# A change to a kernel

A Trainium2 kernel in raw Bass. Each change is traced through the code before it is run; then its result is given, and at the end why.

## The inputs

From the reference program:

~~~python
D_MODEL = 1024
BATCH = 1
SEQ = 256
DEPTH = 1
HEAD_DIM = D_MODEL // 16
N_FOX_HEADS = 8
N_MOBA_HEADS = 8
FOX_WIDTH = N_FOX_HEADS * HEAD_DIM
MOBA_WIDTH = N_MOBA_HEADS * HEAD_DIM
IN_COLS = 3 * FOX_WIDTH + N_FOX_HEADS + 3 * MOBA_WIDTH + 2 * D_MODEL
Q_BLOCK = 128
MOBA_BLOCK = 256
MOBA_TOPK = 3
MOBA_Q_CHUNK = 32
PEER_HEADS = 8
PEER_N_KEYS = 128
PEER_N_EXPERTS = PEER_N_KEYS * PEER_N_KEYS
PEER_TOPK = 16
PEER_QUERY_DIM = 256
PEER_HALF = PEER_QUERY_DIM // 2
PEER_TOKEN_CHUNK = 128
EPS = 1e-6
NEG = -1e30
kernel_name = "hybrid_fox_moba_peer_adaln_block"
_drawn_inputs = setup_inputs
def setup_inputs(seed: int = 0) -> dict:
    key = jax.random.key(seed)
    ks = jax.random.split(key, 20)
    D = D_MODEL
    nrm = lambda k, shape, s: jax.random.normal(k, shape, jnp.float32) * s
    return {
        "x": nrm(ks[0], (BATCH, SEQ, D), 1.0),
        "c": nrm(ks[1], (BATCH, D), 1.0),
        "w_ada": nrm(ks[2], (DEPTH, D, 6 * D), D ** -0.5),
        "b_ada": nrm(ks[3], (DEPTH, 6 * D), 0.02),
        "norm1_g": 1.0 + nrm(ks[4], (DEPTH, D), 0.05),
        "w_in": nrm(ks[5], (DEPTH, D, IN_COLS), D ** -0.5),
        "b_fgate": jnp.linspace(1.0, 4.0, N_FOX_HEADS, dtype=jnp.float32)[None, :] + nrm(ks[6], (DEPTH, N_FOX_HEADS), 0.1),
        "fox_q_g": 1.0 + nrm(ks[7], (DEPTH, HEAD_DIM), 0.05),
        "fox_k_g": 1.0 + nrm(ks[8], (DEPTH, HEAD_DIM), 0.05),
        "moba_q_g": 1.0 + nrm(ks[9], (DEPTH, HEAD_DIM), 0.05),
        "moba_k_g": 1.0 + nrm(ks[10], (DEPTH, HEAD_DIM), 0.05),
        "w_up_fox": nrm(ks[11], (DEPTH, FOX_WIDTH, D), FOX_WIDTH ** -0.5),
        "w_up_moba": nrm(ks[12], (DEPTH, MOBA_WIDTH, D), MOBA_WIDTH ** -0.5),
        "w_out": nrm(ks[13], (DEPTH, D, D), D ** -0.5),
        "norm2_g": 1.0 + nrm(ks[14], (DEPTH, D), 0.05),
        "w_peer_q": nrm(ks[15], (DEPTH, D, PEER_HEADS * PEER_QUERY_DIM), D ** -0.5),
        "peer_sub_keys": nrm(ks[16], (DEPTH, PEER_HEADS, 2, PEER_N_KEYS, PEER_HALF), PEER_HALF ** -0.5),
        "peer_u": nrm(ks[17], (DEPTH, PEER_N_EXPERTS, D), D ** -0.5),
        "peer_v": nrm(ks[18], (DEPTH, PEER_N_EXPERTS, D), (PEER_HEADS * PEER_TOPK) ** -0.5),
    }
def setup_inputs(seed=0):
    import zlib
    import numpy as np
    out = dict(_drawn_inputs(seed))
    spreads = {}
    factors = {'b_ada': 3.555,
     'norm1_g': 3.81,
     'fox_q_g': 8.0,
     'fox_k_g': 8.0,
     'moba_q_g': 8.0,
     'moba_k_g': 8.0,
     'norm2_g': 7.963}
    for name, (base, spread) in spreads.items():
        noise = np.random.default_rng([zlib.crc32(name.encode()), seed]).standard_normal(out[name].shape)
        drawn = base * np.exp(spread * noise) if base else spread * noise
        out[name] = jnp.asarray(drawn.astype(out[name].dtype))
    for name, factor in factors.items():
        out[name] = (out[name] * factor).astype(out[name].dtype)
    return out
~~~

## The kernel

This version passes the check below. Parts that the changes do not touch are left out, as marked.

~~~python
import math
from contextlib import ExitStack
import concourse.bass as bass
from concourse import mybir
F32 = mybir.dt.float32
F32R = mybir.dt.float32r
U32 = mybir.dt.uint32
I32 = mybir.dt.int32
ALU = mybir.AluOpType
ACT = mybir.ActivationFunctionType
AX_X = mybir.AxisListType.X
P = 128
# ... lines 13 to 15 left out
HEADS = 8
TOPK = 16
# ... lines 18 to 21 left out
NW = 4
NHI = 6
NLO = 4
# ... lines 25 to 27 left out
QA, VA, KA, QB, KB, VB = range(6)
QK = (QA, KA, QB, KB)
NZ_QKV = 6
LAG = 2
HEAD_PAIRS = HEADS // 2
LOW_ROW = 32
NZ = 10
# ... lines 35 to 49 stand in the diff
OUT_WIDTH = (256, 512)
EARLY = 8
ROWS = 2 * HEADS * TOPK
# ... lines 53 to 65 left out
def plan_buffers():
    order, waiting = [], list(BUFFERS)
    fills, last, table = {}, {}, []
# ... lines 69 to 75 left out
        last[name] = n
# ... lines 77 to 82 left out
    return [m - 1, m] if m % 2 == 1 else []
def z_order(tiles):
    items = []
# ... lines 86 to 95 stand in the diff
def query_items(t, m):
    return [("qp", t, m)] + [("sc", t, m)] * (len(scored(t, m)) > 0)
def psum_plan(tiles):
    items = [("xT", t, h) for t in range(tiles) for h in range(2)]
    items += z_order(tiles)
    for u in range(ALL_STEPS):
        for what, i in (("S", u), ("PT", u - LAG), ("y", u - LAG - 1)):
# ... lines 103 to 124 left out
def block_kernel(nc, x, small, b_ada, b_fgate, norm2_g, ada_t, in_t, up_t, out_t, peer_t, keys_t, peer_uv, out):
    T, D = x.shape[1], x.shape[2]
    TILES = T // P
    KD = D // P
    HALF = D // 2
    NG = TILES * HEADS
    GW = HEADS * HD
    slopes = [2.0 ** (-8.0 * (h + 1) / HEADS) for h in range(HEADS)]
    plan = psum_plan(TILES)
# ... lines 134 to 145 stand in the diff
            return ctx.enter_context(nc.sbuf_tensor(name, shape, dt))
        def sem(name):
            return ctx.enter_context(nc.semaphore(name))
        ring = sb("ring", [P, NW, KD, 512])
        kz = sb("kz", [P, 2, HEAD_PAIRS, 2, T])
        v_sb = sb("v_sb", [P, TILES, 2, GW])
        with ExitStack() as first:
            def sb_first(name, shape):
                return first.enter_context(nc.sbuf_tensor(name, shape, F32R))
            hT_hi = sb_first("hT_hi", [P, KD, T])
            hT_lo = sb_first("hT_lo", [P, KD, T])
            w_hi = sb_first("w_hi", [P, NHI, 512])
            w_lo = sb_first("w_lo", [P, NLO, 512])
            sel = sb_first("sel", [P, HEADS, P])
        extra = sb("extra", [P, 2 * D])
        sc = sb("sc", [P, LISTS * P])
        tT = sb("tT", [P, TILES, KD, P])
# ... lines 163 to 170 stand in the diff
        h2 = gates[:, 0, :, :].rearrange("p a n -> p (a n)").rearrange("p (t d) -> p t d", t=TILES)
        rows = sb("rows", [P, 5, D])
        wide = rows[:, 3, :]
        score = sb("score", [P, NS, 2, T])
# ... lines 175 to 178 left out
        xn_row1 = extra[:, 0:D]
        flat = score[:, 0:2, :, :].rearrange("p i a n -> p (i a n)")
        qn = flat.rearrange("p (a n) -> p a n", n=512)
        sums_first = flat.rearrange("p (a n) -> p a n", a=2)
# ... lines 183 to 191 left out
        cols = sm[:, 0:72]
        gain = sm[:, 72:76]
        wf = sm[:, 76:140].rearrange("p (k h) -> p k h", h=HEADS)
        group_no = {(t, n): n + t * len(GROUPS[0]) for t in range(TILES) for n in range(len(GROUPS[t]))}
        silu = sb("silu", [P, KD])
        mod = sb("mod", [P, 16])
        a1 = sb("a1", [P, KD])
        bf = sb("bf", [HEADS, 1])
# ... lines 200 to 203 left out
        ident = sb("ident", [P, P])
        ones = sb("ones", [P, P])
# ... lines 206 to 212 left out
        nrm = sb("nrm", [P, 4, TILES * HEADS])
# ... lines 214 to 222 left out
        late_id = sb("late_id", [P, 2, SPLIT], I32)
        adot = mask[:, 0:2 * TOPK]
        gel = mask[:, 2 * TOPK:3 * TOPK]
# ... lines 226 to 231 stand in the diff
        ring_rows = ring[:].rearrange("p a k n -> p (a k n)").rearrange("p (s d) -> p s d", d=2 * D)
        places = {"V": v_sb[:].rearrange("p t g n -> p (t g n)"), "E": extra[:],
                  "G": gates[:, 1, :, :].rearrange("p a n -> p (a n)"),
                  "W": rows[:, 0:2, :].rearrange("p r d -> p (r d)"),
# ... lines 236 to 265 left out
        s_chunk = [sem(f"chunk_landed{n}") for n in range(NW)]
        s_peer = [sem(f"query_weights_landed{n}") for n in range(4)]
        s_keys = sem("sub_keys_landed")
        s_zero = sem("rows_zeroed")
        s_zero_f = sem("forget_rows_zeroed")
# ... lines 271 to 280 stand in the diff
        s_sigmoid = sem("gate_ready")
        s_const = sem("constants_ready")
        s_pool = sem("pool_step")
        s_dve = sem("dve_step")
# ... lines 285 to 287 left out
        s_silu = sem("silu_ready")
# ... lines 289 to 291 left out
        s_xn = sem("row_ready_for_transpose")
# ... lines 293 to 305 left out
        s_h = sem("hT_blocks_ready")
        s_h1 = sem("second_tile_hT_blocks_ready")
        s_h_hi = sem("hT_hi_ready")
        s_h_lo = sem("hT_lo_ready")
        s_turned = sem("q_or_k_turned")
        s_turned_read = sem("q_or_k_in_sbuf")
        s_w_hi = sem("weights_hi_ready")
        s_w_lo = sem("weights_lo_ready")
        s_w_used = sem("weight_block_multiplied")
# ... lines 315 to 334 left out
        def bank(key):
            if key in turned_no:
                n = turned_no[key] % 2
                return ps_y[:, n * 512:(n + 1) * 512]
            return banks[plan[key] % NB]
        def await_item(eng, key):
            if key in turned_no:
                eng.wait_ge(s_turned, turned_no[key] + 1)
            else:
                eng.wait_ge(s_item, plan[key] + 1)
        def read(ins, key):
            return ins.then_inc(s_turned_read if key in turned_no else s_bank[plan[key] % NB], 1)
        def await_read(eng, key):
            if key in turned_no:
# ... lines 349 to 356 stand in the diff
                eng.wait_ge(s_acc, m + 1)
            elif m == QA:
                await_item(eng, ("z", QA, TILES - 1))
            else:
                eng.wait_ge(s_w_lo, (m + 1) * KD - PLAIN)
# ... lines 362 to 368 stand in the diff
                eng.wait_ge(s_gate, (n - NZ_QKV + 1) * TILES)
        def await_first_use(eng, name):
            if name in "VS":
                await_item(eng, ("qp", 1, 3))
            elif name == "E":
                await_item(eng, ("qp", 1, 5))
            elif name[0] == "K":
                await_item(eng, ("qp", 1, 7))
            elif name == "G":
                await_read(eng, ("up", 1, 1, 1))
            elif name in "WX":
# ... lines 380 to 412 stand in the diff
            await_item(sp, ("S", 1, 1, HEAD_PAIRS - 1))
            sp.dma_start(x_sb[:], x[0].rearrange("(t p) d -> p t d", p=P)).then_inc(s_x, 16)
            peer_run(0, 0)
            await_item(sp, ("y", 1, 1, HEAD_PAIRS - 1))
            for r in range(2):
                peer_run(1, r)
            await_item(sp, ("up", 0, 1, 1))
# ... lines 420 to 428 left out
            for t in range(TILES):
                for h in range(2):
                    cut = slice(h * HALF, (h + 1) * HALF)
                    sp.wait_ge(s_yrow, 2 * t + h + 1)
                    sp.dma_start(out[0, t * P:(t + 1) * P, cut], x_sb[:, t, cut]).then_inc(s_stored, 16)
            sp.wait_ge(s_stored, 32 * TILES)
        @block.gpsimd
        def _(pool):
            pool.memset(ones[:], 1.0).then_inc(s_pool, 1)
            pool.memset(ident[:], 0.0).then_inc(s_pool, 1)
# ... lines 439 to 446 stand in the diff
            pool.iota(iota_i[:], pattern=[[1, TOPK]], base=0, channel_multiplier=0).then_inc(s_pool, 1)
            pool.wait_ge(s_pool, 6)
# ... lines 449 to 451 left out
            pool.affine_select(out=mask[:], in_=mask[:], compare_op=ALU.is_ge, fill=-NEG, base=P,
                               pattern=[[-1, T]], channel_multiplier=1).then_inc(s_const, 1)
            pool.affine_select(out=sel[:], in_=sel[:], compare_op=ALU.not_equal, fill=1.0, base=0,
                               pattern=[[-1, HEADS], [0, P]], channel_multiplier=1).then_inc(s_pool, 1)
# ... lines 456 to 485 left out
            for late in range(SPLIT):
                pool.indirect_dma_start(
                    v_row(ROWS - SPLIT + late), None, halves,
                    bass.IndirectOffsetOnAxis(ap=late_id[:, 1, late:late + 1], axis=0)).then_inc(s_late_v[late], 16)
        @block.vector
        def _(dve):
            steps = [0]
            def link(ins):
                steps[0] += 1
# ... lines 495 to 501 stand in the diff
                dve.wait_ge(s_root, roots[0])
                link(dve.reciprocal(r, q))
# ... lines 504 to 518 stand in the diff
                        bias = rows[:, MOD_ROW[r], h * HALF:(h + 1) * HALF]
                        link(dve.scalar_tensor_tensor(out=acc, in0=w, scalar=silu[:, 0:1], in1=bias,
                                                      op0=ALU.mult, op1=ALU.add))
                        continue
                    ins = dve.scalar_tensor_tensor(out=acc, in0=w, scalar=silu[:, k:k + 1], in1=acc,
                                                   op0=ALU.mult, op1=ALU.add)
                    if k < KD - 1:
                        link(ins)
                    else:
                        ins.then_inc(s_acc, 1)
            def low_parts(first, last):
                for j in range(first, min(last, NZ * KD)):
                    n, k = j // KD, j % KD
# ... lines 532 to 600 stand in the diff
            def forget_plus_one():
                dve.wait_ge(s_fexp, 1)
                dve.tensor_scalar(b, b, 1.0, None, ALU.add).then_inc(s_fone, 1)
            def forget_sums():
# ... lines 605 to 607 left out
                dve.tensor_tensor_scan(a, b, xs, 0.0, ALU.mult, ALU.add).then_inc(s_F, 1)
# ... lines 609 to 612 left out
            def norm_piece(c_, piece):
                first = QK.index(c_) * TILES
# ... lines 615 to 621 left out
                elif piece <= 2 * TILES:
                    t = piece - TILES - 1
                    key = ("z", c_, t)
                    if z_seen[0] >= 2:
                        pc, pt = [(a, b) for a in QK for b in range(TILES)][z_seen[0] - 2]
                        await_item(dve, ("qkT", pc, pt))
                    ins = dve.tensor_tensor(
                        qn[:, z_seen[0] % 2, :].rearrange("p (h d) -> p h d", d=HD),
                        bank(key)[:].rearrange("p (h d) -> p h d", d=HD),
                        nrm[:, 0, t * HEADS:(t + 1) * HEADS].unsqueeze(2).to_broadcast([P, HEADS, HD]), ALU.mult)
# ... lines 632 to 652 stand in the diff
                    forget_sums()
                if c_ == VB:
                    await_item(dve, "Fcol")
                    read(dve.tensor_copy(fcol[:].rearrange("p t h -> p (t h)"),
                                         bank("Fcol")[:, 0:TILES * HEADS]), "Fcol")
                    await_read(dve, "Fcol")
            def between(u):
# ... lines 660 to 662 left out
                first = ADA_LATE_FIRST * KD + sum(ADA_STEP[:u])
# ... lines 664 to 852 left out
            def finish(t):
                for h in range(2):
# ... lines 855 to 858 left out
                    cut = slice(h * HALF, (h + 1) * HALF)
# ... lines 860 to 891 left out
        def _(act):
            rooted = [0]
            def root(count):
                rooted[0] += 1
                act.wait_ge(s_var, rooted[0])
                act.activation(nrm[:, 2, 0:count], nrm[:, 0, 0:count], ACT.Sqrt).then_inc(s_root, 1)
            act.dma_start(bf[:], b_fgate.rearrange("a h -> h a")).then_inc(s_bf, 16)
            act.wait_ge(s_small, 16)
            act.activation(silu[:], cols[:, 0:KD], ACT.Sigmoid).then_inc(s_sig, 1)
            act.wait_ge(s_pool, 1)
            act.activation(root_of_one[:], ones[:, 0:1], ACT.Sqrt).then_inc(s_warm, 1)
            act.wait_ge(s_x, 16)
            for t in range(TILES):
# ... lines 905 to 939 stand in the diff
            def forget_log():
                act.wait_ge(s_fone, 1)
                act.activation(fx[0:HEADS, 1, :], f_spare, ACT.Ln).then_inc(s_fln, 1)
            def forget_high():
                act.wait_ge(s_F, 1)
                act.activation(F_parts[0:HEADS, :], fx[0:HEADS, 1, :], ACT.Copy).then_inc(s_F_hi, 1)
            qk_items = [("z", a, b) for a in QK for b in range(TILES)]
            qk = 0
            def qk_out(c_, t):
# ... lines 949 to 951 left out
                g, to = place // 2, slice(t * P, (t + 1) * P)
# ... lines 953 to 955 left out
                else:
                    act.wait_ge(s_zero_k, 1)
                    for j in range(2):
                        rows_j = slice(HD * j, HD * (j + 1))
                        ins = act.activation(kz[rows_j, g, :, j, to], turned[rows_j], ACT.Copy,
                                             scale=gain[rows_j, place:place + 1])
                read(ins, key)
            def row_out(n):
                key = ("ada", n)
                await_item(act, key)
                r, h = MOD_ROW[(n - ADA_FIRST) // 2], n % 2
# ... lines 967 to 981 stand in the diff
                        forget_log()
                    if c_ - 1 in QK and k == TILES:
                        root(TILES * HEADS)
                for t in range(TILES):
                    key = ("z", c_, t)
                    await_item(act, key)
                    if c_ in QK:
                        if qk >= 2:
                            await_read(act, qk_items[qk - 2])
                        act.activation(tmp[:, qk % 2, :], bank(key)[:], ACT.Square).then_inc(s_sq, 1)
# ... lines 992 to 999 stand in the diff
            def between(u):
                for m in gates_done(u):
                    act.wait_ge(s_gate, m + 1)
                    act.activation(gates[:, m % TILES, m // TILES, :], ps_y[:, (m % 2) * 512:(m % 2 + 1) * 512],
                                   ACT.Copy).then_inc(s_gz, 1)
# ... lines 1005 to 1151 left out
        def _(pe):
            def fill(key):
                n = plan[key]
                if n >= NB:
                    pe.wait_ge(s_bank[n % NB], n // NB)
                return banks[n % NB]
# ... lines 1158 to 1166 stand in the diff
                    ins = pe.transpose(b[:, j * P:(j + 1) * P], src, ident[:])
                done(ins)
# ... lines 1169 to 1207 stand in the diff
                for t, spot in enumerate(spots):
                    at = slice(t * P, (t + 1) * P)
                    pe.matmul(spot, hT_hi[:, k, at], hi, start=(k == 0), stop=False)
                    pe.matmul(spot, hT_lo[:, k, at], hi, start=False, stop=False)
                    ins = pe.matmul(spot, hT_hi[:, k, at], lo, start=False, stop=(k == KD - 1))
                    if k == KD - 1:
                        ins.then_inc(ready, 1)
                if k < KD - 1:
                    ins.then_inc(s_w_used, 1)
            def turn_qk(c_):
                for t in range(TILES):
                    key = ("qkT", c_, t)
                    await_read(pe, ("z", c_, t))
# ... lines 1221 to 1236 stand in the diff
                        ins = pe.transpose(b[:, t * HEADS:(t + 1) * HEADS], fx[0:HEADS, 1, t * P:(t + 1) * P],
                                           ident[0:HEADS, 0:HEADS])
                    done(ins)
                elif key[0] == "ada":
# ... lines 1241 to 1256 stand in the diff
            def gate_block(n):
                j = NZ_QKV * KD + n
# ... lines 1259 to 1270 left out
            def attention():
                for u in range(ALL_STEPS):
# ... lines 1273 to 1290 left out
                    if 0 <= u - LAG < len(ITEMS):
# ... lines 1292 to 1295 left out
                        for m in range(t + 1):
                            for j in range(2):
                                at = (2 * m + j) * P
# ... lines 1299 to 1369 left out
            def add_rows(pair):
                for n in (2 * pair, 2 * pair + 1):
# ... lines 1372 to 1375 left out
                    for h in range(2):
                        cut = slice(h * HALF, (h + 1) * HALF)
# ... lines 1378 to 1411 left out
def kernel(**inputs):
# ... lines 1413 to 1418 left out
    def columns(v):
        return v.reshape(-1, 128).T
    def tiled(w, width):
        return w.reshape(w.shape[0] // 128, 128, w.shape[1] // width, width).transpose(2, 1, 0, 3)
# ... lines 1423 to 1428 stand in the diff
    data = {
        "x": a["x"],
        "small": np.concatenate([columns(a["c"]), columns(a["norm1_g"]), columns(a["norm2_g"]), columns(a["b_ada"]),
                                 gains, w_f], axis=1),
# ... lines 1433 to 1439 stand in the diff
        "peer_t": tiled(a["w_peer_q"][0], 512),
        "keys_t": a["peer_sub_keys"][0].reshape(16, 128, 128).transpose(2, 0, 1),
        "peer_uv": np.concatenate([a["peer_u"][0], a["peer_v"][0]], axis=1),
    }
    for name in _INS:
        v = np.ascontiguousarray(data[name])
        arrays[f"in_{name}"] = v
        args.append(nc.dram_tensor(f"in_{name}", v.shape, mybir.dt.from_np(v.dtype), kind="ExternalInput").ap())
# ... lines 1448 to 1451 left out
~~~

## The check

Each version is built for the chip and then run in the instruction-level simulator with its race detector on. The run must end, and the outputs must be finite and agree with the reference within bounds. A version can fail by a data race, a semaphore race, a deadlock, NaN or inf, wrong values, a read of memory that it has not written, or a refusal by the build. The simulator fills memory that was never written with NaN and refuses most reads of bytes that still belong to an earlier tile.

## Change 1, to the kernel above

~~~diff
--- before.py
+++ after.py
@@ -35,15 +35,16 @@
 NGATE = NZ - NZ_QKV
 ADA = 12
 ADA_FIRST = 4
-ADA_PE = ((5, 6, 7), (5, 6, 7), (5, 6, 7), (3, 6, 7))
-PLAIN = 4
+PIECE_PE = ((7,), (7,), (7,), (6, 7))
+PLAIN = 8
 MOD_ROW = (0, 2, 1, 4)
-ADA_DURING = {QA: 4, KA: 5}
+ADA_DURING = {KA: ((4, 0, 8),), QB: ((5, 0, 3),), KB: ((5, 3, 6),), VB: ((5, 6, 8),)}
+ADA_ROW_AFTER = {QB: 4}
 ITEMS = [(t, g, p) for t in range(2) for g in range(2) for p in range(HEAD_PAIRS)]
 ALL_STEPS = len(ITEMS) + LAG + 1
-ADA_LATE = {3: 6, 6: 7, 10: 8, 14: 9, 16: 10}
+ADA_LATE_FIRST = 6
+ADA_LATE = {1: 5, 3: 6, 6: 7, 10: 8, 14: 9, 16: 10}
 ADA_LAST = 11
-ADA_LATE_FIRST = min(ADA_LATE.values())
 ADA_STEP = (3, 3, 3, 3, 2, 2, 2, 2, 2, 2, 2, 2, 3, 3, 3, 3, 3, 3, 2)
 GATE_STEP = (2, 2, 2, 2, 2, 3, 3, 2, 2, 1, 1, 2, 1, 1, 1, 2, 2, 1, 0)
 PAIRS = TOPK // 2
@@ -86,10 +87,8 @@
     behind = []
     for c in range(NZ_QKV):
         items += [("z", c, t) for t in range(tiles)]
-        if c - 1 in ADA_DURING:
-            items.append(("ada", ADA_DURING[c - 1]))
-        if c == QA:
-            items.append("f")
+        if c in ADA_ROW_AFTER:
+            items.append(("ada", ADA_ROW_AFTER[c]))
         if c == KB:
             items.append("Fcol")
     return items
@@ -134,12 +133,20 @@
     assert sum(GATE_STEP) == NGATE * KD and len(GATE_STEP) == ALL_STEPS
     assert sum(ADA_STEP) == (ADA - ADA_LATE_FIRST) * KD and len(ADA_STEP) == ALL_STEPS
     assert TILES == 2 and KD == 8 and GW == 512 and NG * TOPK == ROWS
-    chunks = [("ada", n) for n in range(ADA_FIRST)]
-    chunks += [("z", QA), ("z", VA), ("ada", 4), ("z", KA), ("ada", 5), ("z", QB), ("z", KB), ("z", VB)]
+    pieces = [("ada", 0), ("z", QA), ("ada", 1), ("ada", 2), ("ada", 3)]
+    slot_of = dict(zip(pieces, (3, 0, 1, 2, 3)))
+    chunks = [("z", VA), ("z", KA), ("ada", 4), ("z", QB), ("ada", 5), ("z", KB), ("z", VB)]
     chunks += [("z", 6), ("ada", 6), ("z", 7), ("ada", 7), ("z", 8), ("ada", 8), ("ada", 9), ("z", 9), ("ada", 10), ("ada", 11)]
     chunks += [("up", 0), ("up", 1), ("out", 0), ("out", 1)]
-    chunk_no = {key: n for n, key in enumerate(chunks)}
-    assert [chunk_no[key] % NW for key in (("up", 0), ("up", 1), ("out", 0), ("out", 1))] == [2, 3, 0, 1]
+    slot_of.update(zip(chunks, (1, 2, 3, 0, 1, 2, 3, 0, 1, 2, 3, 0, 1, 2, 3, 0, 1, 2, 3, 0, 1)))
+    in_slot, landings, held_by = {}, {}, {}
+    for key in pieces + chunks:
+        held_by[key] = in_slot.get(slot_of[key])
+        in_slot[slot_of[key]] = key
+    for slot in range(NW):
+        for n, key in enumerate([key for key in chunks if slot_of[key] == slot]):
+            landings[key] = n + 1
+    assert [slot_of[key] for key in (("up", 0), ("up", 1), ("out", 0), ("out", 1))] == [2, 3, 0, 1]
     table = plan_buffers()
     with ExitStack() as ctx:
         def sb(name, shape, dt=F32):
@@ -163,8 +170,6 @@
         skT = sb("skT", [P, LISTS, P])
         diag = sb("diag", [P, ND, P])
         spare = sb("spare", [P, 2 * D])
-        pads = diag[:, 0, 0:(KD + 1) * (2 * ADA_FIRST - 1)].rearrange("p (k c) -> p k c", k=KD + 1)
-        mod_rows = diag[0:ADA_FIRST, 4:8, :].rearrange("p a n -> p (a n)")
         x_sb = sb("x_sb", [P, TILES, D])
         gates = sb("gates", [P, TILES, 4, 512])
         hT = gates[:, 0, :, :].rearrange("p a n -> p (a n)").rearrange("p (k t) -> p k t", t=T)
@@ -226,6 +231,10 @@
         ew = mask[:, 3 * TOPK:4 * TOPK]
         banks = [ctx.enter_context(nc.psum_tensor(f"bank{b}", [P, 512], F32)) for b in range(NB)]
         ps_y = ctx.enter_context(nc.psum_tensor("ps_y", [P, D], F32))
+        def piece_cols(j, part):
+            at = (4 * j + part) * 4
+            return ps_y[:, at:at + 4]
+        f_ps = ps_y[0:HEADS, 512:512 + T]
         K_flat = kz[:].rearrange("p g a j t -> p (g a j t)")
         K_rows = K_flat.rearrange("p (s d) -> p s d", d=2 * D)
         K_chunk = K_flat.rearrange("p (k n) -> p k n", n=512)
@@ -271,10 +280,12 @@
         s_zero_k = sem("other_heads_rows_of_keys_zeroed")
         s_bias = sem("ada_bias_rows_loaded")
         s_acc = sem("ada_partials_ready")
-        s_ada_half = sem("first_half_of_chunk_landed")
+        s_piece = [[sem(f"modulation_piece{j}_half{h}_landed") for h in range(2)] for j in range(ADA_FIRST)]
+        s_first = [sem(f"first_chunk_part{j}_landed") for j in range(ADA_FIRST)]
         s_summed = sem("ada_partials_summed")
-        s_mod_rows = sem("first_modulation_rows_copied")
-        s_mod_cols = sem("first_modulation_columns_ready")
+        s_rstd = sem("inverse_roots_of_x_ready")
+        s_f = sem("forget_logits_ready")
+        s_f_read = sem("forget_logits_read")
         s_a1 = sem("norm1_factors_ready")
         s_gate = sem("gate_product_ready")
         s_gz = sem("gate_logits_ready")
@@ -349,8 +360,10 @@
                 eng.wait_ge(s_turned_read, turned_no[key] + 1)
             else:
                 eng.wait_ge(s_bank[plan[key] % NB], plan[key] // NB + 1)
-        def await_chunk_read(eng, n):
-            what, m = chunks[n]
+        def await_chunk(eng, key):
+            eng.wait_ge(s_chunk[slot_of[key]], 16 * landings[key])
+        def await_chunk_read(eng, key):
+            what, m = key
             if what == "ada" and m < ADA_FIRST:
                 eng.wait_ge(s_summed, m + 1)
             elif what == "ada":
@@ -362,7 +375,7 @@
         def await_block(eng, j):
             n, k = j // KD, j % KD
             if k < KD - 1:
-                eng.wait_ge(s_w_used, n * (KD - 1) + k + 1 - PLAIN)
+                eng.wait_ge(s_w_used, (n - 1) * (KD - 1) + k + 1)
             elif n < NZ_QKV:
                 await_item(eng, ("z", n, TILES - 1))
             else:
@@ -380,33 +393,41 @@
                 eng.wait_ge(s_h2, 2 * TILES)
             else:
                 await_item(eng, {"0": ("o", 1, 0), "1": ("o", 1, 1), "2": ("up", 1, 1, 0), "3": ("up", 1, 1, 1)}[name[1]])
+        def h_ready(eng, t, k):
+            if k % 4 == 3:
+                await_read(eng, ("xT", t, k // 4))
+            else:
+                eng.wait_ge((s_h, s_h1)[t], k // 4 * 3 + k % 4 + 1)
         def gates_done(u):
             return [n // KD * TILES + t for n in gate_blocks(u) if n % KD == KD - 1 for t in range(TILES)]
         block = ctx.enter_context(nc.Block())
         @block.sync
         def _(sp):
-            def chunk(n):
-                what, m = chunks[n]
-                if n >= NW:
-                    await_chunk_read(sp, n - NW)
-                dst = ring[:, n % NW, :, :]
+            def chunk(key):
+                what, m = key
+                await_chunk_read(sp, held_by[key])
+                dst = ring[:, slot_of[key], :, :]
                 src = {"ada": ada_t, "z": in_t, "up": up_t, "out": out_t}[what][m]
-                sp.dma_start(dst, src).then_inc(s_chunk[n % NW], 16)
+                sp.dma_start(dst, src).then_inc(s_chunk[slot_of[key]], 16)
             def peer_run(m, r):
                 first, last = peer_from[m][r:r + 2]
                 sp.dma_start(peer_runs[m][r], peer_t[m, :, first:last, :]).then_inc(s_peer[m], 16)
             sp.dma_start(sm[:], small).then_inc(s_small, 16)
             sp.dma_start(x_sb[:], x[0].rearrange("(t p) d -> p t d", p=P)).then_inc(s_x, 16)
-            for n in range(ADA_FIRST - 1):
-                chunk(n)
-            n, part = ADA_FIRST - 1, KD // 2
-            sp.dma_start(ring[:, n, 0:part, :], ada_t[n, :, 0:part, :]).then_inc(s_ada_half, 16)
-            sp.dma_start(ring[:, n, part:KD, :], ada_t[n, :, part:KD, :]).then_inc(s_chunk[n], 16)
+            for j in range(ADA_FIRST):
+                key = ("ada", j)
+                if held_by[key] is not None:
+                    await_chunk_read(sp, held_by[key])
+                for h in range(2):
+                    half = slice(h * KD // 2, (h + 1) * KD // 2)
+                    sp.dma_start(ring[:, slot_of[key], half, :], ada_t[j, :, half, :]).then_inc(s_piece[j][h], 16)
+                two = slice(2 * j, 2 * j + 2)
+                sp.dma_start(ring[:, slot_of["z", QA], two, :], in_t[QA, :, two, :]).then_inc(s_first[j], 16)
             sp.wait_ge(s_zero, 2)
             for r, at in zip(MOD_ROW, (2, 3, 4, 5)):
                 sp.dma_start(rows[0:1, r, :], b_ada[0:1, at * D:(at + 1) * D]).then_inc(s_bias, 16)
-            for n in range(ADA_FIRST, len(chunks)):
-                chunk(n)
+            for key in chunks:
+                chunk(key)
             await_block(sp, NZ * KD - 1)
             sp.dma_start(g2_row, norm2_g[0].partition_broadcast(P)).then_inc(s_g2, 16)
             sp.dma_start(skT[:], keys_t).then_inc(s_keys, 16)
@@ -439,8 +460,6 @@
             pool.wait_ge(s_pool, 2)
             pool.affine_select(out=ident[:], in_=ident[:], compare_op=ALU.not_equal, fill=1.0, base=0,
                                pattern=[[-1, P]], channel_multiplier=1).then_inc(s_const, 1)
-            for n in (slice(0, 3), slice(4, 5)):
-                pool.memset(rows[:, n, :], 0.0).then_inc(s_zero, 1)
             pool.memset(mask[:], 0.0).then_inc(s_pool, 1)
             pool.memset(sel[:].bitcast(F32), 0.0).then_inc(s_pool, 1)
             pool.iota(dist_i, pattern=[[-1, T]], base=P, channel_multiplier=1).then_inc(s_pool, 1)
@@ -495,7 +514,7 @@
                 ins.then_inc(s_dve, 1)
                 dve.wait_ge(s_dve, steps[0])
             roots = [0]
-            def inverse_root(n, count):
+            def inverse_root(n, count, ready=None):
                 v, r, q, m = (nrm[:, j, 0:count] for j in range(4))
                 roots[0] += 1
                 dve.tensor_scalar(v, ss[:, 0:count], 1.0 / n, EPS, ALU.mult, ALU.add).then_inc(s_var, 1)
@@ -504,15 +523,18 @@
                 link(dve.tensor_tensor(m, r, r, ALU.mult))
                 link(dve.tensor_tensor(m, m, v, ALU.mult))
                 link(dve.tensor_scalar(m, m, -0.5, 1.5, ALU.mult, ALU.add))
-                link(dve.tensor_tensor(v, r, m, ALU.mult))
+                ins = dve.tensor_tensor(v, r, m, ALU.mult)
+                if ready is None:
+                    link(ins)
+                else:
+                    ins.then_inc(ready, 1)
             def partials(first, last):
                 for j in range(first, last):
                     n, k = j // KD, j % KD
                     acc = sums[:, n % 2, :]
-                    no = chunk_no["ada", n]
-                    w = ring[:, no % NW, k, :]
+                    w = ring[:, slot_of["ada", n], k, :]
                     if k == 0:
-                        dve.wait_ge(s_chunk[no % NW], 16 * (no // NW + 1))
+                        await_chunk(dve, ("ada", n))
                         if n >= ADA_FIRST + 2:
                             await_item(dve, ("ada", n - 2))
                         r, h = (n - ADA_FIRST) // 2, n % 2
@@ -532,69 +554,68 @@
                     dve.wait_ge(s_w_hi, j + 1 - PLAIN)
                     if j >= PLAIN + NLO:
                         await_block(dve, j - NLO)
-                    w = ring[:, chunk_no["z", n] % NW, k, :]
+                    w = ring[:, slot_of["z", n], k, :]
                     dve.tensor_tensor(w_lo[:, j % NLO, :], w, w_hi[:, j % NHI, :].bitcast(F32),
                                       ALU.subtract).then_inc(s_w_lo, 1)
-            def partials_first(n):
-                acc = sums_first[:, n % 2, :]
-                dve.wait_ge(s_ada_half if n == ADA_FIRST - 1 else s_chunk[n], 16)
-                if n >= 2:
-                    dve.wait_ge(s_summed, n - 1)
-                ins = dve.tensor_scalar(acc, ring[:, n, 0, :], silu[:, 0:1], None, ALU.mult)
-                for k in range(1, KD):
-                    if k in ADA_PE[n]:
+            def piece(j, first, last):
+                acc = sums_first[:, j % 2, :]
+                for k in range(first, last):
+                    w = ring[:, slot_of["ada", j], k, :]
+                    if k == 0:
+                        dve.wait_ge(s_piece[j][0], 16)
+                        if j >= 2:
+                            dve.wait_ge(s_summed, j - 1)
+                        link(dve.tensor_scalar(acc, w, silu[:, 0:1], None, ALU.mult))
                         continue
-                    link(ins)
-                    if n == ADA_FIRST - 1 and k >= KD // 2:
-                        dve.wait_ge(s_chunk[n], 16)
-                    ins = dve.scalar_tensor_tensor(out=acc, in0=ring[:, n, k, :], scalar=silu[:, k:k + 1],
-                                                   in1=acc, op0=ALU.mult, op1=ALU.add)
-                ins.then_inc(s_acc, 1)
-            middle = slice(ADA_FIRST - 1, ADA_FIRST)
-            link(dve.memset(pads, 0.0))
-            link(dve.memset(pads[:, KD, middle], 1.0))
+                    if k == KD // 2:
+                        dve.wait_ge(s_piece[j][1], 16)
+                    ins = dve.scalar_tensor_tensor(out=acc, in0=w, scalar=silu[:, k:k + 1], in1=acc,
+                                                   op0=ALU.mult, op1=ALU.add)
+                    if k + 1 in PIECE_PE[j]:
+                        ins.then_inc(s_acc, 1)
+                    else:
+                        link(ins)
+            def h_low(n):
+                cut = slice(2 * n, 2 * n + 2)
+                dve.wait_ge(s_h_hi, n + 1)
+                dve.tensor_tensor(hT_lo[:, cut, :], hT[:, cut, :], hT_hi[:, cut, :].bitcast(F32),
+                                  ALU.subtract).then_inc(s_h_lo, 1)
+            def columns_of(base, j):
+                return base.rearrange("p (a k) -> p a k", a=2)[:, :, 2 * j:2 * j + 2]
+            for n in (slice(0, 3), slice(4, 5)):
+                dve.memset(rows[:, n, :], 0.0).then_inc(s_zero, 1)
             dve.wait_ge(s_small, 16)
             dve.wait_ge(s_sig, 1)
             dve.tensor_tensor(silu[:], silu[:], cols[:, 0:KD], ALU.mult).then_inc(s_silu, 1)
             dve.wait_ge(s_silu, 1)
-            dve.tensor_copy(pads[:, 0:KD, middle], silu[:].unsqueeze(2)).then_inc(s_silu, 1)
             for n in (0, 2):
                 link(dve.tensor_scalar(gain[:, n:n + 1], gain[:, n:n + 1], -HD ** -0.5, None, ALU.mult))
             dve.wait_ge(s_sq, TILES)
-            inverse_root(D, TILES)
-            for t in range(TILES):
-                dve.tensor_scalar(xn_row1 if t else wide, x_sb[:, t, :], nrm[:, 0, t:t + 1], None,
-                                  ALU.mult).then_inc(s_xn, 1)
-            for n in range(ADA_FIRST):
-                partials_first(n)
-            dve.wait_ge(s_mod_cols, 1)
-            link(dve.tensor_tensor(mod[:].rearrange("p (n m) -> p n m", m=4),
-                                   ps_y[:, 512:512 + 4 * ADA_FIRST].rearrange("p (m n) -> p n m", n=ADA_FIRST),
-                                   cols[:, 24:24 + 4 * ADA_FIRST].rearrange("p (n m) -> p n m", m=4), ALU.add))
-            dve.scalar_tensor_tensor(out=a1[:], in0=mod[:, 8:16], scalar=1.0, in1=cols[:, 8:16],
-                                     op0=ALU.add, op1=ALU.mult).then_inc(s_a1, 1)
-            dve.wait_ge(s_a1, 1)
-            for k in range(KD):
-                key = ("xT", 0, k // 4)
-                ins = dve.tensor_scalar(hT[:, k, 0:P], bank(key)[:, (k % 4) * P:(k % 4 + 1) * P],
-                                        a1[:, k:k + 1], mod[:, k:k + 1], ALU.mult, ALU.add)
-                if k % 4 == 3:
-                    read(ins, key)
-                else:
-                    ins.then_inc(s_h, 1)
-            def h_low():
-                for n in range(KD // 2):
-                    cut = slice(2 * n, 2 * n + 2)
-                    dve.wait_ge(s_h_hi, n + 1)
-                    dve.tensor_tensor(hT_lo[:, cut, :], hT[:, cut, :], hT_hi[:, cut, :].bitcast(F32),
-                                      ALU.subtract).then_inc(s_h_lo, 1)
+            inverse_root(D, TILES, s_rstd)
+            for j in range(ADA_FIRST):
+                piece(j, 0, PIECE_PE[j][0])
+                if j:
+                    h_low(j - 1)
+                to = columns_of(mod[:], j)
+                parts = len(PIECE_PE[j]) + 1
+                dve.wait_ge(s_summed, j + 1)
+                link(dve.tensor_reduce(to, ps_y[:, 16 * j:16 * j + 4 * parts].rearrange("p (s a k) -> p a k s", a=2, k=2),
+                                       AX_X, ALU.add))
+                link(dve.tensor_tensor(to, to, columns_of(cols[:, 24:24 + 2 * KD], j), ALU.add))
+                two = slice(2 * j, 2 * j + 2)
+                dve.scalar_tensor_tensor(out=a1[:, two], in0=mod[:, KD + 2 * j:KD + 2 * j + 2], scalar=1.0,
+                                         in1=cols[:, KD + 2 * j:KD + 2 * j + 2],
+                                         op0=ALU.add, op1=ALU.mult).then_inc(s_a1, 1)
+            h_low(ADA_FIRST - 1)
+            low_parts(KD, KD + NLO)
             xs, a, b = fx[0:HEADS, 0, :], fx[0:HEADS, 1, :], f_spare
             def forget_logits():
                 dve.wait_ge(s_bf, 16)
                 dve.wait_ge(s_zero_f, 2)
-                await_item(dve, "f")
-                read(dve.tensor_scalar(xs, bank("f")[0:HEADS, 0:T], bf[:, 0:1], None, ALU.add), "f")
-                await_read(dve, "f")
+                dve.wait_ge(s_zero_k, 1)
+                dve.wait_ge(s_f, 1)
+                dve.tensor_scalar(xs, f_ps, bf[:, 0:1], None, ALU.add).then_inc(s_f_read, 1)
+                dve.wait_ge(s_f_read, 1)
                 link(dve.scalar_tensor_tensor(out=a, in0=xs, scalar=-1.0, in1=xs, op0=ALU.mult, op1=ALU.min))
                 dve.tensor_scalar(xs, xs, 0.0, None, ALU.min).then_inc(s_fneg, 1)
                 dve.wait_ge(s_fneg, 1)
@@ -632,21 +653,18 @@
                     read(ins, key)
                     z_seen[0] += 1
             dve.wait_ge(s_bias, 4 * 16)
-            for c_ in range(NZ_QKV):
-                if c_ == QA:
-                    h_low()
-                    low_parts(PLAIN, KD)
-                if c_ == KA:
+            for c_ in range(VA, NZ_QKV):
+                if c_ == VA:
                     forget_logits()
                 for k in range(KD):
                     j = c_ * KD + NLO + k
-                    if j >= KD:
-                        low_parts(j, j + 1)
+                    low_parts(j, j + 1)
                     if c_ - 1 in QK:
                         norm_piece(c_ - 1, k)
-                    if c_ in ADA_DURING:
-                        j = ADA_DURING[c_] * KD + k
-                        partials(j, j + 1)
+                    for n, first, last in ADA_DURING.get(c_, ()):
+                        m = first + k - (KD - (last - first))
+                        if m >= first:
+                            partials(n * KD + m, n * KD + m + 1)
                     if c_ == KA and k == 4:
                         forget_plus_one()
                 if c_ == KA:
@@ -905,35 +923,39 @@
                 squared = gates[:, 1, 2 * t:2 * t + 2, :].rearrange("p a n -> p (a n)")
                 act.activation(squared, x_sb[:, t, :], ACT.Square, accum_out=ss[:, t:t + 1]).then_inc(s_sq, 1)
             root(TILES)
+            act.wait_ge(s_rstd, 1)
+            for t in range(TILES):
+                act.activation(xn_row1 if t else wide, x_sb[:, t, :], ACT.Copy,
+                               scale=nrm[:, 0, t:t + 1]).then_inc(s_xn, 1)
             act.wait_ge(s_zero_f, 2)
             act.activation(kz[:].rearrange("p g a j t -> p (g a j) t"),
                            fx[:, 0, :].unsqueeze(1).to_broadcast([P, 4 * HEAD_PAIRS, T]), ACT.Copy).then_inc(s_zero_k, 1)
-            act.wait_ge(s_summed, ADA_FIRST)
-            act.activation(mod_rows, ps_y[0:ADA_FIRST, 0:512], ACT.Copy).then_inc(s_mod_rows, 1)
-            act.wait_ge(s_a1, 1)
-            for k in range(KD):
-                key = ("xT", 1, k // 4)
-                ins = act.activation(hT[:, k, P:2 * P], bank(key)[:, (k % 4) * P:(k % 4 + 1) * P],
-                                     ACT.Identity, scale=a1[:, k:k + 1], bias=mod[:, k:k + 1])
-                if k % 4 == 3:
-                    read(ins, key)
-                else:
-                    ins.then_inc(s_h1, 1)
-            def h_high():
-                await_read(act, ("xT", 0, 1))
-                await_read(act, ("xT", 1, 1))
-                for n in range(KD // 2):
-                    cut = slice(2 * n, 2 * n + 2)
-                    act.activation(hT_hi[:, cut, :], hT[:, cut, :], ACT.Copy).then_inc(s_h_hi, 1)
+            def h_high(j):
+                for t in range(TILES):
+                    for k in (2 * j, 2 * j + 1):
+                        h_ready(act, t, k)
+                cut = slice(2 * j, 2 * j + 2)
+                act.activation(hT_hi[:, cut, :], hT[:, cut, :], ACT.Copy).then_inc(s_h_hi, 1)
+            for j in range(ADA_FIRST):
+                act.wait_ge(s_a1, j + 1)
+                for k in (2 * j, 2 * j + 1):
+                    for t in range(TILES):
+                        key = ("xT", t, k // 4)
+                        ins = act.activation(hT[:, k, t * P:(t + 1) * P], bank(key)[:, (k % 4) * P:(k % 4 + 1) * P],
+                                             ACT.Identity, scale=a1[:, k:k + 1], bias=mod[:, k:k + 1])
+                        if k % 4 == 3:
+                            read(ins, key)
+                        else:
+                            ins.then_inc((s_h, s_h1)[t], 1)
+                h_high(j)
             def round_weights(first, last):
                 for j in range(first, min(last, NZ * KD)):
                     n, k = j // KD, j % KD
-                    no = chunk_no["z", n]
-                    if k == 0 or j == PLAIN:
-                        act.wait_ge(s_chunk[no % NW], 16 * (no // NW + 1))
+                    if k == 0:
+                        await_chunk(act, ("z", n))
                     if j >= PLAIN + NHI:
                         await_block(act, j - NHI)
-                    act.activation(w_hi[:, j % NHI, :], ring[:, no % NW, k, :], ACT.Copy).then_inc(s_w_hi, 1)
+                    act.activation(w_hi[:, j % NHI, :], ring[:, slot_of["z", n], k, :], ACT.Copy).then_inc(s_w_hi, 1)
             def forget_exp():
                 act.wait_ge(s_fneg, 1)
                 act.activation(f_spare, fx[0:HEADS, 1, :], ACT.Exp).then_inc(s_fexp, 1)
@@ -967,15 +989,13 @@
                 read(act.activation(rows[:, r, h * HALF:(h + 1) * HALF], bank(key)[:], ACT.Copy), key)
             for c_ in range(NZ_QKV):
                 if c_ == QA:
-                    h_high()
-                    round_weights(PLAIN, PLAIN + NHI)
-                for k in range(KD):
+                    round_weights(KD, KD + NHI)
+                for k in range(KD if c_ else 0):
                     if c_ - 1 in QK and k == KD - 1:
                         for t in range(TILES):
                             qk_out(c_ - 1, t)
                     j = c_ * KD + NHI + k
-                    if j >= PLAIN + NHI:
-                        round_weights(j, j + 1)
+                    round_weights(j, j + 1)
                     if c_ == KA and k == 3:
                         forget_exp()
                     if c_ == KA and k == 6:
@@ -992,8 +1012,8 @@
                         qk += 1
                     else:
                         read(act.activation(v_sb[:, t, 0 if c_ == VA else 1, :], bank(key)[:], ACT.Copy), key)
-                if c_ - 1 in ADA_DURING:
-                    row_out(ADA_DURING[c_ - 1])
+                if c_ in ADA_ROW_AFTER:
+                    row_out(ADA_ROW_AFTER[c_])
                 if c_ == KA:
                     forget_high()
             act.activation(root_of_one[:], ones[:, 0:1], ACT.Exp).then_inc(s_warm, 1)
@@ -1158,9 +1178,8 @@
             def done(ins):
                 return ins.then_inc(s_item, 1)
             def chunk(key):
-                n = chunk_no[key]
-                pe.wait_ge(s_chunk[n % NW], 16 * (n // NW + 1))
-                return ring[:, n % NW, :, :]
+                await_chunk(pe, key)
+                return ring[:, slot_of[key], :, :]
             def turn(key, srcs):
                 b = fill(key)
                 for j, src in enumerate(srcs):
@@ -1169,39 +1188,52 @@
             def ada_row(n):
                 pe.wait_ge(s_acc, n + 1)
                 done(pe.matmul(fill(("ada", n))[:], ones[:], sums[:, n % 2, :], start=True, stop=True))
-            def ada_first(n):
-                to = ps_y[0:ADA_FIRST, 0:512]
-                mine = slice(ADA_FIRST - 1 - n, 2 * ADA_FIRST - 1 - n)
-                pe.wait_ge(s_ada_half if n == ADA_FIRST - 1 else s_chunk[n], 16)
-                for k in ADA_PE[n]:
-                    if n == ADA_FIRST - 1 and k >= KD // 2:
-                        pe.wait_ge(s_chunk[n], 16)
-                    pe.matmul(to, pads[:, k, mine], ring[:, n, k, :], start=(n == 0 and k == ADA_PE[0][0]), stop=False)
-                pe.wait_ge(s_acc, n + 1)
-                pe.matmul(to, pads[:, KD, mine], sums_first[:, n % 2, :], start=False,
-                          stop=(n == ADA_FIRST - 1)).then_inc(s_summed, 1)
+            def piece_direct(j):
+                pe.wait_ge(s_piece[j][1], 16)
+                for part, k in enumerate(PIECE_PE[j]):
+                    for m in range(4):
+                        pe.matmul(piece_cols(j, part + 1)[:, m:m + 1], ring[:, slot_of["ada", j], k, m * P:(m + 1) * P],
+                                        silu[:, k:k + 1], start=True, stop=True)
+            def piece_sum(j):
+                pe.wait_ge(s_acc, j + 1)
+                for m in range(4):
+                    ins = pe.matmul(piece_cols(j, 0)[:, m:m + 1], sums_first[:, j % 2, m * P:(m + 1) * P],
+                                    ones[:, 0:1], start=True, stop=True)
+                ins.then_inc(s_summed, 1)
+            def forget_part(j):
+                for k in (2 * j, 2 * j + 1):
+                    ins = pe.matmul(f_ps, wf[:, k, :], hT[:, k, :], start=(k == 0), stop=(k == KD - 1))
+                if j == ADA_FIRST - 1:
+                    ins.then_inc(s_f, 1)
+            def first_part(j, spots):
+                pe.wait_ge(s_first[j], 16)
+                for k in (2 * j, 2 * j + 1):
+                    for t in range(TILES):
+                        h_ready(pe, t, k)
+                        ins = pe.matmul(spots[t], hT[:, k, t * P:(t + 1) * P], ring[:, slot_of["z", QA], k, :],
+                                        start=(k == 0), stop=(k == KD - 1))
+                        if k == KD - 1:
+                            done(ins)
             pe.wait_ge(s_const, 1)
-            pe.wait_ge(s_silu, 2)
+            pe.wait_ge(s_silu, 1)
+            piece_direct(0)
             for t in range(TILES):
                 pe.wait_ge(s_xn, t + 1)
                 row = xn_row1 if t else wide
                 for h in range(2):
                     turn(("xT", t, h), [row[:, (4 * h + j) * P:(4 * h + j + 1) * P] for j in range(4)])
-            for n in range(ADA_FIRST):
-                ada_first(n)
-            pe.wait_ge(s_mod_rows, 1)
-            for m in range(4):
-                ins = pe.transpose(ps_y[:, 512 + ADA_FIRST * m:512 + ADA_FIRST * (m + 1)],
-                                   mod_rows[:, m * P:(m + 1) * P], ident[0:ADA_FIRST, 0:ADA_FIRST])
-            ins.then_inc(s_mod_cols, 1)
-            def h_ready(t, k):
-                if k % 4 == 3:
-                    await_read(pe, ("xT", t, k // 4))
-                else:
-                    pe.wait_ge((s_h, s_h1)[t], k // 4 * 3 + k % 4 + 1)
+            first_spots = [fill(("z", QA, t))[:] for t in range(TILES)]
+            for j in range(ADA_FIRST):
+                if j:
+                    piece_direct(j)
+                piece_sum(j)
+                if j:
+                    forget_part(j - 1)
+                first_part(j, first_spots)
+            forget_part(ADA_FIRST - 1)
             def fast_block(j, spots, ready):
                 k = j % KD
-                if j < KD:
+                if j < 2 * KD:
                     pe.wait_ge(s_h_lo, k // 2 + 1)
                 hi, lo = w_hi[:, j % NHI, :], w_lo[:, j % NLO, :]
                 pe.wait_ge(s_w_lo, j + 1 - PLAIN)
@@ -1221,16 +1253,13 @@
                     n = turned_no[key]
                     if n >= 2:
                         pe.wait_ge(s_turned_read, n - 1)
+                    elif n == 1:
+                        pe.wait_ge(s_f_read, 1)
                     for j in range(4):
                         ins = pe.transpose(bank(key)[:, j * P:(j + 1) * P], qn[:, n % 2, j * P:(j + 1) * P], ident[:])
                     ins.then_inc(s_turned, 1)
             for key in z_order(TILES):
-                if key == "f":
-                    b = fill(key)
-                    for k in range(KD):
-                        ins = pe.matmul(b[0:HEADS, 0:T], wf[:, k, :], hT[:, k, :], start=(k == 0), stop=(k == KD - 1))
-                    done(ins)
-                elif key == "Fcol":
+                if key == "Fcol":
                     pe.wait_ge(s_F, 1)
                     b = fill(key)
                     for t in range(TILES):
@@ -1241,16 +1270,10 @@
                     ada_row(key[1])
                 elif key[0] == "z":
                     c_, t = key[1:]
-                    if t:
+                    if t or c_ == QA:
                         continue
                     spots = [fill(("z", c_, t))[:] for t in range(TILES)]
-                    if c_ == QA:
-                        w = chunk(("z", c_))
-                        for k in range(PLAIN):
-                            for t in range(TILES):
-                                h_ready(t, k)
-                                pe.matmul(spots[t], hT[:, k, t * P:(t + 1) * P], w[:, k, :], start=(k == 0), stop=False)
-                    for k in range(0 if c_ else PLAIN, KD):
+                    for k in range(KD):
                         if c_ - 1 in QK and k == KD - 1:
                             turn_qk(c_ - 1)
                         fast_block(c_ * KD + k, spots, s_item)
@@ -1423,6 +1446,9 @@
     w_in = a["w_in"][0]
     f_at = 3 * 512
     at = [0, 1024, 512] + [f_at + 8 + n * 512 for n in range(7)]
+    w_ada = a["w_ada"][0]
+    first = [w_ada[:, at_ + 256 * j:at_ + 256 * (j + 1)] for j in range(4) for at_ in (0, 1024)]
+    w_ada = np.concatenate(first + [w_ada[:, 2048:]], axis=1)
     w_z = np.concatenate([w_in[:, c:c + 512] for c in at], axis=1)
     w_f = w_in[:, f_at:f_at + 8].reshape(8, 128, 8).transpose(1, 0, 2).reshape(128, 64)
     gains = np.stack([np.tile(a[name][0], 2) for name in ("fox_q_g", "fox_k_g", "moba_q_g", "moba_k_g")], axis=1)
@@ -1433,7 +1459,7 @@
         "b_ada": a["b_ada"],
         "b_fgate": a["b_fgate"],
         "norm2_g": a["norm2_g"],
-        "ada_t": tiled(a["w_ada"][0], 512),
+        "ada_t": tiled(w_ada, 512),
         "in_t": tiled(w_z, 512),
         "up_t": np.concatenate([tiled(a[name][0], 1024) for name in ("w_up_fox", "w_up_moba")]),
         "out_t": tiled(a["w_out"][0], 512),
~~~

### Trace

1. Hunks in order:
- Constants: `PIECE_PE`, `PLAIN` 4→8, `ADA_DURING` as triples, `ADA_ROW_AFTER`, `ADA_LATE` gains step 1 for row 5.
- `z_order`: drops "f", moves ("ada",4) after QB, leaves row 5 to the late table.
- Chunk tables: `slot_of`, `held_by`, `landings` replace `chunk_no`.
- `pads` and `mod_rows` leave `diag`; `piece_cols` and `f_ps` enter `ps_y`.
- Semaphores `s_piece`, `s_first`, `s_rstd`, `s_f`, `s_f_read`; two waits by key; the offset in `await_block`.
- Shared `h_ready`; SP loads by halves and QA quarters; row zeroing moves from Pool to DVE.
- DVE: `inverse_root(ready)`, `piece`, `h_low(n)`, reduce into `mod`, the new loop from VA.
- ACT: xn rows, all hT, `h_high(j)`, rounding from block 8.
- PE: `piece_direct`, `piece_sum`, `forget_part`, `first_part`.
- Host: `w_ada` columns reordered.

2. Slots. Pieces take ada0→3, QA→0, ada1→1, ada2→2, ada3→3, so `held_by` of ada3 is ada0. The 21 chunks meet a 21-entry slot tuple: VA→1 (held ada1), KA→2 (ada2), ada4→3 (ada3), QB→0 (QA), ada5→1 (VA), KB→2 (KA), VB→3 (ada4), z6→0 (QB), ada6→1 (ada5), ending with up 2,3 and out 0,1 as asserted. Landings count only `chunks`, and pieces signal other semaphores, so the first landing of each `s_chunk` is 16.

3. Is ada3 loaded over ada0 too early? SP waits `s_summed` ≥ 1, which `piece_sum(0)` raises on its last matmul. PE has waited `s_acc` ≥ 1, raised by DVE at k=6 (k+1=7 is in `PIECE_PE[0]`), and its own read of k=7 is earlier on PE, whose matmuls complete in order, as the Trainium skill's TensorE page states. For j=3 the last DVE k is 5, since 6 is in the tuple, so `s_acc` reaches 4 and ada4 later makes it 5. The direct matmuls use only k 6 and 7, both under `s_piece[j][1]`. Every DMA in this startup group that can overlap another has its own semaphore. That reuse is ordered.

4. SP's other holds. VA waits `s_summed` ≥ 2, QB waits item ("z",QA,1), the last item done in `first_part(3)`. ada5 waits `s_w_lo` ≥ (1+1)*8−8 = 8, the last low part of VA, itself after the matching high part. z6 waits 4*8−8 = 24. No hold asks for work that needs its own chunk.

5. Layout of the modulation. Host chunk j holds columns 256j..+256 and 1024+256j..+256, so m=0,1 are shift blocks 2j,2j+1 and m=2,3 scale blocks. `piece_cols` puts part s at 16j+4s, and "p (s a k) -> p a k s" makes m = 2a+k. For j=3 there are three parts, columns 48 to 59; for j=0, columns 0 to 7. Each is written before the read. `columns_of(mod, j)` is columns 2j,2j+1 and 8+2j,8+2j+1. The bias is at cols 24..39 because c, norm1 and norm2 take 8 each. `a1` uses cols 8+2j, norm1. The values agree.

6. PSUM flags. Each column matmul has `start=True, stop=True` in one bank. By the skill's PSUM page a start clears bits over the bank, not data; no group there accumulates, so lost bits change nothing. `f_ps` does accumulate over eight matmuls, but lies in columns 512..767 of `ps_y`, the other bank, where nothing else starts meanwhile. The QA spots have plan numbers 4 and 5; NB's definition is left out, but `fill` and the plan arithmetic are used uniformly, and a fill would wait if slots wrapped.

7. Could DVE's reduce collide with PE in `ps_y` bank 0? After `piece_sum(0)` PE goes to `first_part(0)`, where `h_ready` waits on hT from ACT; ACT waits `s_a1` ≥ 1; DVE raises that after the linked reduce. Only then does `piece_direct(1)` write bank 0. The same chain holds through j=3, and `turn_qk` number 0 comes after `first_part(3)`. Number 1 goes into the bank of `f_ps` and has `pe.wait_ge(s_f_read, 1)`. DVE raises it at the read of `f_ps`, at the start of VA. Ordered both times.

8. Startup cycle? DVE j=0: piece, `s_acc` 1, wait `s_summed` 1. PE: direct(0), transposes on `s_xn`, `piece_sum(0)`. ACT gives `s_xn` after `s_rstd`, which DVE raises before any piece. Then `s_a1` 1, ACT hT blocks 0 and 1, `s_h_hi` 1, PE `first_part(0)`. DVE j=1: piece(1), `h_low(0)` on `s_h_hi` ≥ 1, already reachable; PE `piece_sum(1)`. Last: `h_low(3)` needs `s_a1` 4, just raised. No circle.

9. hT readiness. ACT produces k=2j,2j+1 for t=0,1. k=0,1,2 give `s_h` 1,2,3; k=3 the bank read; k=4 wants 1*3+0+1 = 4. Counts match for both tiles. ACT does not itself await xT items, but `s_a1` ≥ 1 implies `piece_sum(0)`, behind all four transpose groups on PE. `forget_part(j-1)` runs after `first_part(j-1)` has waited for both tiles.

10. Weight ring. ACT rounds 8..13, then VA's k gives 14..21; DVE does 8..11, then 12..19. Round 14 awaits block 8: `s_w_used` ≥ (1−1)*7+0+1 = 1, raised by the first fast block. Block 15 is awaited by item ("z",VA,1). Block 16 asks 8, the eighth increment, as 8..14 gave seven. The `s_h_lo` wait now covers `j < 2 * KD`, blocks 8..15. Round 8 waits its chunk, because its k is 0.

11. Late modulation rows. ada4 runs in KA, k=0..7 → m=0..7. ada5: QB k=5..7 → 0..2, KB k=5..7 → 3..5, VB k=6,7 → 6,7, each once and in order. `ada_row(4)` waits `s_acc` 5, raised in KA, before QB ends. ACT's `row_out(4)` is after QB, like the plan. `ADA_STEP` gives 3,3,3, so ada7 begins in step 2 and waits item ("ada",5), planned at step 1. The loops that consume `ADA_LATE` in attention are left out; row 5 uses the same table as row 6.

12. Moved writers. Rows 0..2 and 4 are zeroed by DVE, and SP's bias DMAs still wait `s_zero` ≥ 2; `wide` is row 3, disjoint. DVE later overwrites `nrm[:, 0]`; ACT's reads of it precede `s_xn`, PE's transposes and `s_summed`, which DVE awaits. `fx` row 0 is read by ACT's zeroing of `kz`; the added `dve.wait_ge(s_zero_k, 1)` closes that overwrite. `ones` is complete before `s_const` ≥ 1, through `s_pool` ≥ 2. `s_silu` now has one increment and PE asks 1.

13. Operands. The [128,128] by [128,1] fp32 matmuls end in PSUM; the reduce has one PSUM input and an SBUF output; ACT's per-partition scale on Copy has the form `qk_out` uses. The argument order of `tensor_reduce` cannot be confirmed from printed lines. Semaphores grow by about twelve; the total cannot be formed.

14. Forecast: no fault survives. The riskiest new access is DVE's reduce of `ps_y` bank 0 beside PE's next pieces, closed by `h_ready(pe, t, k)` in `first_part`. The remaining doubt lies in left-out attention lines and in the reduce signature. A pass is expected.

Verdict before the run: it passes the check (chance of passing: 86 in 100).

### Result

The version passed the check. It also gave the right result on a Trainium2 chip.

## Why change 1 passed

A near version failed with a data race:

~~~text
PsumBankConflict: PSUM bank conflict (core 0): PE WRITE(ps_y) and the earlier DVE READ(ps_y) both use PSUM bank 6, partitions 0-31, and nothing orders them: the earlier instruction is DVE instruction #19 and engine PE is only synchronized with DVE instructions through #18.
Prior Instruction I-1264 : DVE TensorTensor wait:S[modulation_blocks_multiplied]>=1 out=[dt.float32@mod_set:[[16, 128], [8, 2], [1, 2]]] in=[dt.float32@ps_y_set+4:[[1024, 128], [1, 4]], dt.float32@sm_set+24:[[140, 128], [8, 2], [1, 2]]] op=AluOpType.add  update:S[dve_step]++1
[cut]
~~~

From that version to this one (the hunks that bear on the fault; one other is left out):

~~~diff
--- before.py
+++ after.py
@@ -284,5 +284,4 @@
         s_first = [sem(f"first_chunk_part{j}_landed") for j in range(ADA_FIRST)]
         s_summed = sem("ada_partials_summed")
-        s_direct = sem("modulation_blocks_multiplied")
         s_rstd = sem("inverse_roots_of_x_ready")
         s_f = sem("forget_logits_ready")
@@ -598,13 +595,12 @@
             for j in range(ADA_FIRST):
                 piece(j, 0, PIECE_PE[j][0])
-                to = columns_of(mod[:], j)
-                for part in range(1, len(PIECE_PE[j]) + 1):
-                    dve.wait_ge(s_direct, sum(len(ks) for ks in PIECE_PE[:j]) + part)
-                    other = columns_of(cols[:, 24:24 + 2 * KD], j) if part == 1 else to
-                    link(dve.tensor_tensor(to, halves_of(piece_cols(j, part)), other, ALU.add))
                 if j:
                     h_low(j - 1)
+                to = columns_of(mod[:], j)
+                parts = len(PIECE_PE[j]) + 1
                 dve.wait_ge(s_summed, j + 1)
-                link(dve.tensor_tensor(to, halves_of(piece_cols(j, 0)), to, ALU.add))
+                link(dve.tensor_reduce(to, ps_y[:, 16 * j:16 * j + 4 * parts].rearrange("p (s a k) -> p a k s", a=2, k=2),
+                                       AX_X, ALU.add))
+                link(dve.tensor_tensor(to, to, columns_of(cols[:, 24:24 + 2 * KD], j), ALU.add))
                 two = slice(2 * j, 2 * j + 2)
                 dve.scalar_tensor_tensor(out=a1[:, two], in0=mod[:, KD + 2 * j:KD + 2 * j + 2], scalar=1.0,
@@ -1197,7 +1193,6 @@
                 for part, k in enumerate(PIECE_PE[j]):
                     for m in range(4):
-                        ins = pe.matmul(piece_cols(j, part + 1)[:, m:m + 1], ring[:, slot_of["ada", j], k, m * P:(m + 1) * P],
+                        pe.matmul(piece_cols(j, part + 1)[:, m:m + 1], ring[:, slot_of["ada", j], k, m * P:(m + 1) * P],
                                         silu[:, k:k + 1], start=True, stop=True)
-                    ins.then_inc(s_direct, 1)
             def piece_sum(j):
                 pe.wait_ge(s_acc, j + 1)
~~~

The weak place is `ps_y` columns 0 to 59, one PSUM bank. There PE writes single columns through `piece_direct` and `piece_sum`, and DVE reads them into `mod`. The PSUM page says a bank is to be guarded by bank and quadrant, not by address.

In the passing version DVE reads the bank once per piece: `dve.wait_ge(s_summed, j + 1)`, then the `tensor_reduce` over all parts. PE has by then issued every write of piece j. Its next write there is `piece_direct(j + 1)`, or after the last piece the first transposes of `turn_qk`; both come behind `first_part(j, first_spots)`, whose `h_ready` needs hT from ACT, which waits `s_a1`, which DVE raises after the linked reduce.

The near version read part 1 early, after `s_direct`. Its message names a DVE TensorTensor waiting on `modulation_blocks_multiplied` ≥ 1, reading columns 4 to 7 of `ps_y`, against a PE write in bank 6. The offset fits `piece_cols(0, 1)`. The PE write is `piece_sum(0)`, the next one to that bank after `piece_direct(0)`; it writes columns 0 to 3. PE waits only for `s_acc`, raised by the piece's last accumulation before that read, so PE knew DVE through #18 and the read was #19. The columns differ, yet the bank is one. Moving every read behind `s_summed` closes this.

The trace in hindsight. The forecast was right. Step 7 decided it: it asked whether the reduce meets PE in the bank and closed it through `h_ready`, ACT's wait on `s_a1` and the linked reduce. Step 13 left the argument order of `tensor_reduce` open; the passing run settles that. Step 5's column ranges recount to 0 to 7 and 48 to 59. Steps 6 and 11 leaned on left-out lines, the definition of NB and the attention loop that uses `ADA_LATE`; the pass leaves no failure there.

To carry over. When several small matmul results share one PSUM bank, check every read by another engine against all PE writes to that bank, disjoint columns included, and find the semaphore that holds back the next write.
